# A change to a kernel

A Trainium2 kernel in Tile. Each change is traced through the code before it is run; then its result is given, and at the end why.

## The inputs

From the reference program:

~~~python
D_MODEL = 1024
BATCH = 1
SEQ = 512
DEPTH = 2
CTX_LEN = 256
GRID_W = 64
A_WIDTH = 512
A_GROUPS = 4
CHUNK = 128
B_HEADS = 8
B_QK_DIM = 64
B_V_DIM = 2 * B_QK_DIM
B_WIDTH = B_HEADS * B_V_DIM
QK_COLS = 2 * B_HEADS * B_QK_DIM
Q_BLOCK = 128
ROPE_THETA = 10000.0
C_WIDTH = 512
CONV_W = 3
N_BRANCH = 3
D_FF = 2816
EPS = 1e-6
A_U = 0
A_V = A_U + A_WIDTH
B_Q = A_V + A_WIDTH
B_K = B_Q + QK_COLS
B_V = B_K + QK_COLS
C_IN = B_V + B_WIDTH
GATE = C_IN + 3 * C_WIDTH
IN_COLS = GATE + N_BRANCH * D_MODEL
kernel_name = 'hybrid_sgu_diffattn_shortconv_dit'
_drawn_inputs = setup_inputs
def setup_inputs(seed: int = 0) -> dict:
    key = jax.random.key(seed)
    ks = jax.random.split(key, 32)
    D = D_MODEL
    def nrm(k, shape, scale):
        return jax.random.normal(k, shape, jnp.float32) * scale
    return {
        'x': nrm(ks[0], (BATCH, SEQ, D), 1.0),
        'c': nrm(ks[1], (BATCH, D), 1.0),
        'ctx': nrm(ks[2], (BATCH, CTX_LEN, D), 1.0),
        'c_ctx': nrm(ks[3], (D,), 1.0),
        'ada_w': nrm(ks[4], (DEPTH, D, 6 * D), 0.5 * D ** -0.5),
        'ada_b': nrm(ks[5], (DEPTH, 6 * D), 0.02),
        'norm1_g': 1.0 + nrm(ks[6], (DEPTH, D), 0.02),
        'norm2_g': 1.0 + nrm(ks[7], (DEPTH, D), 0.02),
        'w_in': nrm(ks[8], (DEPTH, D, IN_COLS), D ** -0.5),
        'sgu_ln_g': 1.0 + nrm(ks[9], (DEPTH, A_WIDTH), 0.02),
        'sgu_w': nrm(ks[10], (DEPTH, A_GROUPS, CHUNK, CHUNK), CHUNK ** -0.5),
        'sgu_b': 1.0 + nrm(ks[11], (DEPTH, A_GROUPS, CHUNK), 0.02),
        'q_norm_g': 1.0 + nrm(ks[12], (DEPTH, B_QK_DIM), 0.02),
        'k_norm_g': 1.0 + nrm(ks[13], (DEPTH, B_QK_DIM), 0.02),
        'lam_q1': nrm(ks[14], (DEPTH, B_QK_DIM), 0.1),
        'lam_k1': nrm(ks[15], (DEPTH, B_QK_DIM), 0.1),
        'lam_q2': nrm(ks[16], (DEPTH, B_QK_DIM), 0.1),
        'lam_k2': nrm(ks[17], (DEPTH, B_QK_DIM), 0.1),
        'subln_g': 1.0 + nrm(ks[18], (DEPTH, B_V_DIM), 0.02),
        'conv_w': nrm(ks[19], (DEPTH, CONV_W, C_WIDTH), CONV_W ** -0.5),
        'w_br_a': nrm(ks[20], (DEPTH, A_WIDTH, D), A_WIDTH ** -0.5),
        'w_br_b': nrm(ks[21], (DEPTH, B_WIDTH, D), B_WIDTH ** -0.5),
        'w_br_c': nrm(ks[22], (DEPTH, C_WIDTH, D), C_WIDTH ** -0.5),
        'w_out': nrm(ks[23], (DEPTH, D, D), D ** -0.5),
        'ffn_up': nrm(ks[24], (DEPTH, D, 2 * D_FF), D ** -0.5),
        'ffn_conv_w': nrm(ks[25], (DEPTH, CONV_W, 2 * D_FF), CONV_W ** -0.5),
        'ffn_conv_b': nrm(ks[26], (DEPTH, 2 * D_FF), 0.02),
        'ffn_down': nrm(ks[27], (DEPTH, D_FF, D), D_FF ** -0.5),
    }
def setup_inputs(seed=0):
    import zlib
    import numpy as np
    out = dict(_drawn_inputs(seed))
    spreads = {}
    factors = {'norm1_g': 4.613,
     'norm2_g': 17.838,
     'sgu_ln_g': 50.845,
     'sgu_b': 50.054,
     'q_norm_g': 32.15,
     'k_norm_g': 27.687,
     'lam_q1': 3.558,
     'lam_k1': 11.266,
     'lam_q2': 3.613,
     'lam_k2': 4.852,
     'subln_g': 200.0,
     'ffn_conv_b': 21.031}
    for name, (base, spread) in spreads.items():
        noise = np.random.default_rng([zlib.crc32(name.encode()), seed]).standard_normal(out[name].shape)
        drawn = base * np.exp(spread * noise) if base else spread * noise
        out[name] = __import__('jax').numpy.asarray(drawn.astype(out[name].dtype))
    for name, factor in factors.items():
        out[name] = (out[name] * factor).astype(out[name].dtype)
    return out
~~~

## The kernel

This version passes the check below. Parts that the changes do not touch are left out, as marked.

~~~python
import math
from contextlib import ExitStack
from itertools import islice
import numpy as np
import concourse.bass as bass
import concourse.tile as tile
from concourse import mybir
from concourse.masks import make_identity
F32 = mybir.dt.float32
F32R = mybir.dt.float32r
I32 = mybir.dt.int32
AF = mybir.ActivationFunctionType
ALU = mybir.AluOpType
AX = mybir.AxisListType
PSUM = bass.MemoryType.PSUM
DRAM = bass.MemoryType.DRAM
NL, NC, T, D = 512, 256, 768, 1024
# ... lines 18 to 30 left out
def weave(*gens):
    act = [[g, 0.0, float(tot)] for g, tot in gens]
    while act:
        act.sort(key=lambda e: e[1] / e[2])
        e = act[0]
        try:
            e[1] += next(e[0])
        except StopIteration:
            act.remove(e)
class Stream:
    def __init__(self, nc, dram, pool, rbufs, sbufs):
# ... lines 42 to 44 left out
        self.keys, self.loaded, self.split = [], 0, 0
# ... lines 46 to 50 left out
            t = self.pool.tile([128, 1024], F32, tag="wraw", bufs=self.rbufs, name="wraw")
# ... lines 52 to 54 left out
    def split_to(self, n):
        n = min(n, N_HALF)
        while self.split < n:
            i = self.split
# ... lines 59 to 62 left out
            self.nc.scalar.copy(hi, raw)
            self.lo_eng.tensor_tensor(lo, raw, hi.bitcast(F32), ALU.subtract)
            self.hl[i] = (hi, lo)
            self.split += 1
# ... lines 67 to 78 left out
        self.nc, self.dram, self.pool, self.bufs, self.limit = nc, dram, pool, bufs, 0
# ... lines 80 to 89 left out
        self.pool, self.bufs = pool, bufs
# ... lines 91 to 97 left out
class Net:
# ... lines 99 to 102 left out
    def rsqrt(self, pool, v, n, tag):
        y = pool.tile([128, n], F32, tag=tag + "y", bufs=1, name="rsy")
        t = pool.tile([128, n], F32, tag=tag + "t", bufs=1, name="rst")
        nv = pool.tile([128, n], F32, tag=tag + "n", bufs=1, name="rsn")
        self.rsqrt_in(y, v, t, nv)
        return y
    def rsqrt_in(self, y, v, t, nv):
        nc = self.nc
        nc.vector.tensor_scalar(y.bitcast(I32), v.bitcast(I32), 1, None, ALU.logical_shift_right)
        nc.vector.tensor_scalar(y.bitcast(I32), y.bitcast(I32), -1, 0x5F3759DF, ALU.mult, ALU.add)
        nc.vector.tensor_scalar(nv, v, -0.5, None, ALU.mult)
        for _ in range(3):
            nc.vector.tensor_tensor(t, y, y, ALU.mult)
            nc.vector.tensor_tensor(t, t, nv, ALU.mult)
            nc.vector.scalar_tensor_tensor(y, t, 1.5, y, ALU.add, ALU.mult)
    def split(self, hi, lo, x):
        self.nc.scalar.copy(hi, x)
        self.nc.vector.tensor_tensor(lo, x, hi.bitcast(F32), ALU.subtract)
    def gemm(self, w, ks, xs, segs, pss, c0=0, first=True, last=True):
# ... lines 122 to 124 left out
        for i, k in enumerate(ks):
# ... lines 126 to 129 left out
            for (o, m, _), ps in zip(segs, pss):
                nc.tensor.matmul(ps[:, :m], lhsT=hh, rhs=xh[:, o:o + m], start=st, stop=False)
                nc.tensor.matmul(ps[:, :m], lhsT=hh, rhs=xl[:, o:o + m], start=False, stop=False)
            for (o, m, _), ps in zip(segs, pss):
                nc.tensor.matmul(ps[:, :m], lhsT=hl, rhs=xh[:, o:o + m], start=False, stop=sp)
    def fm(self, key, ks=None, xs=None, segs=None, w=None, c0=0, ahead=True):
        segs = segs or self.segs
        w = w or self.ws.take(*key)
        pss = [self.mm.tile([128, 512], F32, tag="mm", name="mm") for _ in segs]
# ... lines 139 to 147 left out
    def ada_fin(self, cols, l, n):
        for s, c in enumerate(cols):
            self.nc.vector.tensor_tensor(self.mod[l][s][:, 4 * n:4 * n + 4], c,
                                         self.pc[l][:, PC_ADAB + 4 * n:PC_ADAB + 4 * n + 4], ALU.add)
    def ada_pe(self, l, n):
        nc = self.nc
        ps = self.ad.tile([128, 512], F32, tag="ad", name="ad")
# ... lines 155 to 164 left out
        nc.scalar.copy(rows, ps[0:2, :])
        yield 1000
        def fin():
            pt = self.ad.tile([128, 512], F32, tag="ad", name="ad")
            for i in range(4):
                nc.tensor.transpose(pt[:, 2 * i:2 * i + 2], rows[:, i * 128:(i + 1) * 128], self.ident[0:2, 0:2])
            pv = pt[:, 0:8].rearrange("p (i s) -> p s i", s=2)
            self.ada_fin([pv[:, s, :] for s in range(2)], l, n)
        yield fin
    def ada_dve(self, l, n):
# ... lines 175 to 177 left out
        for q in range(8):
# ... lines 179 to 181 left out
            for s in range(ns):
                sc = self.silu[:, q, s:s + 1]
                if q == 0:
                    nc.vector.tensor_scalar(acc[s], raw, sc, None, ALU.mult)
                else:
                    nc.vector.scalar_tensor_tensor(acc[s], raw, sc, acc[s], ALU.mult, ALU.add)
# ... lines 188 to 190 left out
        def fin():
            pt = self.ad.tile([128, 512], F32, tag="ad", name="ad")
            for s in range(ns):
                for i in range(4):
                    nc.tensor.matmul(pt[:, 4 * s + i:4 * s + i + 1], lhsT=acc[s][:, i * 128:(i + 1) * 128],
                                     rhs=self.ones[:, 0:1], start=True, stop=True)
            self.ada_fin([pt[:, 4 * s:4 * s + 4] for s in range(ns)], l, n)
        yield fin
    def ada_chunks(self, f, lst):
        pend = None
        for l, n in lst:
            for i, r in enumerate(f(l, n)):
                if pend and i == 1:
                    pend()
                    pend = None
                if callable(r):
                    pend = r
                else:
                    yield r
        if pend:
            pend()
        yield 500
# ... lines 213 to 217 left out
    def scales_set(self, sc, l, which, c0=0, c1=8):
        g = (PC_N1, PC_N2)[which]
        for s, (a, _) in enumerate(sc):
            self.nc.vector.scalar_tensor_tensor(a[:, c0:c1], self.mod[l][s][:, 24 * which + 8 + c0:24 * which + 8 + c1],
                                                1.0, self.pc[l][:, g + c0:g + c1], ALU.add, ALU.mult)
    def sq_acc(self, pool, k, x, o, m):
# ... lines 224 to 228 left out
        else:
            s = pool.tile([128, T], F32, tag="nsq", bufs=2, name="nsq")
            nc.scalar.activation(s[:, o:o + m], x, AF.Square)
            nc.vector.tensor_tensor(self.acc[:, o:o + m], self.acc[:, o:o + m], s[:, o:o + m], ALU.add)
    def norm_stat(self, o, m):
        nc = self.nc
        nb = m // 128
        ps = self.ad.tile([128, 512], F32, tag="ad", name="st")
        for b in range(nb):
            nc.tensor.matmul(ps[:, b:b + 1], lhsT=self.acc[:, o + b * 128:o + (b + 1) * 128],
                             rhs=self.ones[:, 0:1], start=True, stop=True)
        v = self.small.tile([128, nb], F32, tag=f"nv{nb}", bufs=2, name="nv")
        nc.vector.tensor_scalar(v, ps[:, 0:nb], 1.0 / D, EPS, ALU.mult, ALU.add)
        return self.rsqrt(self.small, v, nb, f"n{nb}")
    def norm_rows(self, dst, r, m):
        nc = self.nc
        ps = self.ad.tile([128, 512], F32, tag="ad", name="st")
        for b in range(m // 128):
            nc.tensor.matmul(ps[:, b * 128:(b + 1) * 128], lhsT=r[:, b:b + 1].to_broadcast([128, 128]),
                             rhs=self.ident, start=True, stop=True)
        nc.scalar.copy(dst, ps[:, :m])
    def norm_h(self):
        self.h = []
        for k in range(8):
            hh = self.slots.tile([128, T], F32R, tag=f"H{2 * k}", name="hh")
            hl = self.slots.tile([128, T], F32R, tag=f"H{2 * k + 1}", name="hl")
            self.h.append((hh, hl))
    def norm_apply(self, tmp, sc, xs, rb, seg, cut=8):
        nc = self.nc
        o, m, s = seg
        a, b = sc[s]
        def scaled(k):
            t = tmp()[:, :m]
            nc.vector.scalar_tensor_tensor(t, xs[k], a[:, k:k + 1], rb, ALU.mult, ALU.mult)
            return t
        t = None
        for k in range(8):
# ... lines 266 to 269 left out
            nc.vector.scalar_tensor_tensor(hl, t, b[:, k:k + 1], hh.bitcast(F32), ALU.add, ALU.subtract)
            t = t1
            yield
    def halves(self, pkeys, segs, evac):
        ws, pss = [], []
        def step(k, part, which=None):
            o = part[0]
            for i, key in enumerate(pkeys):
# ... lines 278 to 283 left out
                if len(pss[i]) == j:
                    pss[i].append(self.mm.tile([128, 512], F32, tag="mm", name="mm"))
# ... lines 286 to 297 left out
    def startup(self, xp, xt, load_x, pkeys, evac):
# ... lines 299 to 304 left out
        ada = self.ada_chunks(self.ada_pe, [(0, 0), (0, 2)])
        for k in range(8):
            next(ada)
            if len(xt) < 8:
                load_x()
            next(ada)
            for o, m, _ in (pa, pb):
# ... lines 312 to 316 left out
        for _ in ada:
            pass
        self.ws.split_to(2)
        sc = self.scales(0, 0)
        self.scales_set(sc, 0, 0, 0, 4)
# ... lines 322 to 328 left out
        ga, gb = (self.norm_apply(tmp, sc, [x[:, o:o + m] for x in xt], rb[:, o:o + m], (o, m, s), 4)
                  for o, m, s in (pa, pb))
        g1 = self.ada_chunks(self.ada_dve, [(0, 1)])
        g3 = self.ada_chunks(self.ada_pe, [(0, 3)])
        next(ga)
        for k in range(4):
            for _ in range(2):
                next(g1)
                next(g3)
            if k < 3:
                next(ga)
# ... lines 340 to 342 left out
        next(g3)
        for k in range(4):
            next(gb)
        for q in (g1, g3):
            for _ in q:
                pass
        self.scales_set(sc, 0, 0, 4, 8)
        next(ga)
        for k in range(4):
            step(k, pb)
        for k in range(4, 8):
            step(k, pa)
            next(ga if k < 7 else gb)
        for k in range(4, 8):
            if k > 4:
                next(gb)
# ... lines 359 to 364 left out
    def boundary(self, pool, l, which, xt, pkeys, segs, evac, tail, xb=None, tmpb=None):
        parts = self.parts()
        (ao, am, _), (bo, bm, _) = parts
        sc = self.scales(l, which)
        self.scales_set(sc, l, which)
# ... lines 370 to 379 left out
        for i, w in enumerate(ws):
            ps = self.mm.tile([128, 512], F32, tag="mm", name="mm")
            self.gemm(w, ks, xs, [parts[0]], [ps])
            resid(m0 + i, parts[0], ps)
        for i, w in enumerate(ws):
            ps = self.mm.tile([128, 512], F32, tag="mm", name="mm")
# ... lines 386 to 395 left out
        ga = self.norm_apply(tmp, sc, xa, rb[:, ao:ao + am], parts[0])
        next(ga)
        for k in range(8):
# ... lines 399 to 402 left out
            if k < 7:
                next(ga)
# ... lines 405 to 411 left out
        gb = self.norm_apply(tmp if both else tmpb, sc, [x[:, bo:bo + bm] for x in xt] if both else xb, rbb, parts[1])
        if both:
            for k in range(8):
                next(gb)
# ... lines 416 to 420 left out
    def attn_load(self, l):
        nc = self.nc
        rl = self.slots.tile([128, T], F32, tag="A7", name="rl")
        nc.gpsimd.dma_start(rl[:, 0:RW_N], self.d["rows"][l:l + 1, :].to_broadcast([128, RW_N]))
        cs = self.slots.tile([128, T], F32, tag="B0", name="cs")[:, 0:512].rearrange("p (i b c) -> p i b c", i=2, b=4)
        nc.gpsimd.dma_start(cs, self.d["rope"])
        return rl, cs
    def attn_setup(self, l, pool, rl, cs):
        nc = self.nc
        row = rl[:, 0:RW_N]
# ... lines 431 to 433 left out
        nc.vector.tensor_scalar(row[:, RW_QG:RW_QG + 64], row[:, RW_QG:RW_QG + 64], -0.125, None, ALU.mult)
        nc.vector.tensor_scalar(row[:, RW_QS:RW_QS + 64], row[:, RW_QS:RW_QS + 64], -0.125, None, ALU.mult)
        nc.vector.tensor_copy(self.gqk, row[:, 0:128].rearrange("p (q c) -> p q c", q=2))
        for i, (tab, r0) in enumerate(((self.cosg, RW_QG), (self.sing, RW_QS))):
            for q in range(2):
                for a in range(2):
                    nc.vector.tensor_tensor(
                        tab[:, q].rearrange("p (b a) c -> p b a c", a=2)[:, :, a, :], cs[:, i],
                        row[:, r0 + 64 * q:r0 + 64 * q + 64].unsqueeze(1).to_broadcast([128, 4, 64]), ALU.mult)
        lt = rl[:, 512:640].rearrange("p (i c) -> p i c", i=2)
        lam = row[:, RW_LAM:RW_LAM + 256].rearrange("p (i s c) -> p i s c", i=2, s=2)
        nc.vector.tensor_tensor(lt, lam[:, :, 0, :], lam[:, :, 1, :], ALU.mult)
        ls = pool.tile([128, 2], F32, tag="ls", name="ls")
        nc.vector.tensor_reduce(ls, lt, AX.X, ALU.add)
# ... lines 448 to 450 left out
        nc.vector.tensor_scalar(self.neglam, ls[:, 1:2], ls[:, 0:1], -lam_init, ALU.subtract, ALU.add)
    def qk_proj(self, l, h, pool, st):
# ... lines 453 to 455 left out
        zs = pool.tile([128, 2, 6, 128], F32, tag="zs", bufs=1, name="zs")
        ss = pool.tile([128, 3, 8], F32, tag="ss", bufs=1, name="ss")
        def stats(c):
            q0 = 0 if l == 0 or c < 2 else 1
            sq = pool.tile([128, 2, 256], F32, tag="rt", bufs=2, name="sq")
            nc.scalar.activation(sq[:, q0:], zs[:, q0:, 2 * c:2 * c + 2, :].rearrange("p q b c -> p q (b c)"), AF.Square)
            nc.vector.tensor_reduce(ss[:, c, 4 * q0:], sq[:, q0:].rearrange("p q (s c) -> p (q s) c", c=64), AX.X, ALU.add)
        for b in range(6 if l == 0 else 4):
            ps = self.mm.tile([128, 512], F32, tag="mm", name="mm")
# ... lines 465 to 474 left out
            if b == 5:
                self.ws.ahead()
            nc.scalar.copy(zs[:, :, b, :], ps[:, :256].rearrange("p (q c) -> p q c", q=2))
            if b % 2:
                stats(b // 2)
            yield 1300
        if l == 1:
            ps = self.mm.tile([128, 512], F32, tag="mm", name="mm")
            for k in range(8):
                hi, lo = (wa, wb)[k // 4]
                c = (k % 4) * 256 + 128
                hh, hl = self.h[k]
                nc.tensor.matmul(ps[:, :256], lhsT=hi[:, c:c + 128], rhs=hh[:, 512:768], start=(k == 0), stop=False)
                nc.tensor.matmul(ps[:, :256], lhsT=hi[:, c:c + 128], rhs=hl[:, 512:768], start=False, stop=False)
                nc.tensor.matmul(ps[:, :256], lhsT=lo[:, c:c + 128], rhs=hh[:, 512:768], start=False, stop=(k == 7))
                if k == 3:
                    yield 1300
# ... lines 492 to 504 stand in the diff
        ssf = st["ss"].rearrange("p c s -> p (c s)")
        if l == 1:
            nc.vector.memset(ssf[:, 16:20], 1.0)
        nc.vector.tensor_scalar(ssf, ssf, 1.0 / QD, EPS, ALU.mult, ALU.add)
        st["r"] = self.rsqrt(pool, ssf, 24, "qk")
    def qk_rope(self, l, c, pool, st):
        nc = self.nc
        q0 = 0 if l == 0 or c < 2 else 1
        nq = 2 - q0
        zn = st["zs"][:, q0:, 2 * c:2 * c + 2, :].rearrange("p q b (a e) -> p q (b a) e", a=2)
        rr = st["r"][:, 8 * c + 4 * q0:8 * c + 8].rearrange("p (q s) -> p q s", q=nq)
        nc.vector.tensor_tensor(zn, zn, rr.unsqueeze(3).to_broadcast([128, nq, 4, 64]), ALU.mult)
        yt = pool.tile([128, 2, 4, 64], F32, tag="ry", bufs=2, name="ry")
        y = yt[:, q0:]
        if c < 2:
            t2 = pool.tile([128, 2, 4, 64], F32, tag="rt", bufs=2, name="rt")
            cg, sg = self.cosg[:, :, 4 * c:4 * c + 4, :], self.sing[:, :, 4 * c:4 * c + 4, :]
            nc.vector.tensor_tensor(t2[:, :, :, 0:32], zn[:, :, :, 32:64], sg[:, :, :, 0:32], ALU.mult)
            nc.vector.tensor_tensor(t2[:, :, :, 32:64], zn[:, :, :, 0:32], sg[:, :, :, 32:64], ALU.mult)
            nc.vector.tensor_tensor(y, zn, cg, ALU.mult)
            nc.vector.tensor_tensor(y, y, t2, ALU.add)
        else:
            nc.vector.tensor_tensor(y, zn, self.gqk[:, q0:].unsqueeze(2).to_broadcast([128, nq, 4, 64]), ALU.mult)
        return yt, q0
    def qk_hl(self, yt, q0, pool):
        nc = self.nc
        qs = None
        if q0 == 0:
            qs = pool.tile([128, 4, 192], F32R, tag="qs", bufs=2, name="qs")
            nc.scalar.copy(qs.rearrange("p s (v e) -> p s v e", v=3)[:, :, 0::2, :],
                           yt[:, 0].unsqueeze(2).to_broadcast([128, 4, 2, 64]))
            nc.vector.tensor_tensor(qs[:, :, 64:128], yt[:, 0], qs[:, :, 0:64].bitcast(F32), ALU.subtract)
        ks = pool.tile([128, 4, 128], F32R, tag="ks", bufs=2, name="ks")
        nc.scalar.copy(ks[:, :, 0:64], yt[:, 1])
        nc.vector.tensor_tensor(ks[:, :, 64:128], yt[:, 1], ks[:, :, 0:64].bitcast(F32), ALU.subtract)
        return qs, ks
    def qk_tr(self, l, h, pool, st):
        nc = self.nc
        qT = pool.tile([128, 2, 2, T], F32R, tag="qT", bufs=1, name="qT")
        kT = [self.slots.tile([128, T], F32R, tag=f"B{1 + a}", name="kT") for a in range(2)]
        yield 500
        for c in range(3):
            qs, ks = st.pop(("rope", c))
            t0 = c * 256
            for v in range(3):
                if v < 2 and c == 2 and l == 1:
                    continue
                pt = self.mm.tile([128, 512], F32R, tag="mm", name="mmT")
                for a in range(2):
                    for b in range(2):
                        src = qs[:, 2 * b + a, 64 * v:64 * v + 128] if v < 2 else ks[:, 2 * b + a, :]
                        nc.tensor.transpose(pt[:, (2 * a + b) * 128:(2 * a + b + 1) * 128], src, self.identr)
                pf = pt.bitcast(F32)
                if v < 2:
                    nc.scalar.copy(qT[:, v, :, t0:t0 + 256], pf.rearrange("p (a t) -> p a t", a=2))
                else:
                    for a in range(2):
                        nc.scalar.copy(kT[a][:, t0:t0 + 256], pf[:, 256 * a:256 * a + 256])
# ... lines 563 to 568 left out
    def v_proj(self, l, h, pool, st):
        nc = self.nc
        w = self.ws.take("v", l, h)
        zv = self.slots.tile([128, T], F32, tag="B0", name="zv")
        for o, m, _ in ((0, 512, 0), (512, 256, 1)):
            ps = self.mm.tile([128, 512], F32, tag="mm", name="mm")
# ... lines 575 to 580 left out
            nc.scalar.copy(zv[:, o:o + m], ps[:, :m])
            yield 2.6 * m
        st["zv"] = zv
    def v_tr(self, l, h, pool, st):
# ... lines 585 to 589 left out
        for b0, nb in ((0, 4), (4, 2)):
            pt = self.mm.tile([128, 512], F32, tag="mm", name="mmT")
            for b in range(nb):
                nc.tensor.transpose(pt[:, b * 128:(b + 1) * 128], zv[:, (b0 + b) * 128:(b0 + b + 1) * 128], self.ident)
            pv = pt[:, :nb * 128].rearrange("p (b e) -> p b e", b=nb)
            nc.scalar.copy(vh[:, b0:b0 + nb, :], pv)
            nc.vector.tensor_tensor(vl[:, b0:b0 + nb, :], pv, vh[:, b0:b0 + nb, :].bitcast(F32), ALU.subtract)
            yield 430
    def c_first(self, key, pss, segs):
        _, l, b, i = key
        nc = self.nc
        if b == 1:
            self.cp[i] = self.slots.tile([128, T], F32, tag=("A4", "A5")[i], name="cp")
        for (o, m, _), ps in zip(segs, pss):
            p = self.cp[i][:, o:o + m]
            if b == 1:
                nc.scalar.copy(p, ps[:, :m])
            else:
                nc.vector.tensor_tensor(p, p, ps[:, :m], ALU.mult)
    def c_fill(self, l, pool, scr):
        nc = self.nc
        segs = self.segs
        n = sum(s[1] for s in segs)
        pc = self.pc[l]
        def half(b, i, evac, kind="c", mid=None):
            w = self.ws.take(kind, l, b, i) if kind == "c" else self.ws.take(kind, l, i)
            for o, m, _ in segs:
                ps = self.mm.tile([128, 512], F32, tag="mm", name="mm")
# ... lines 618 to 626 left out
        def mul(dst):
            def f(o, m, ps):
                nc.vector.tensor_tensor(dst[:, o:o + m], dst[:, o:o + m], ps[:, :m], ALU.mult)
            return f
        ps = self.cp
        def first(i):
            ps[i] = self.slots.tile([128, T], F32, tag="B7", name="cp")
            return half(1, i, lambda o, m, q: nc.scalar.copy(ps[i][:, o:o + m], q[:, :m]))
# ... lines 635 to 645 left out
        for i in range(N_VS):
            v = self.slots.tile([128, T], F32, tag=("B0", "B7")[i], name="vg")
            self.vg.append(v)
            yield half(0, i, lambda o, m, q: nc.scalar.copy(v[:, o:o + m], q[:, :m]), "vs")
    def scores(self, pool, st, t0, k0, nk):
# ... lines 651 to 666 left out
        for a in range(2):
            if nk > 256:
                nc.vector.tensor_reduce(mn[:, a:a + 1], ss[a], AX.X, ALU.min)
            if self.np % 3 < 2:
                pa = self.slots.tile([128, T], F32, tag=f"B{3 + 2 * (self.np % 3) + a}", name="pa")
# ... lines 672 to 678 left out
    def combine(self, p, sm, nk):
# ... lines 680 to 683 left out
        nc.vector.tensor_scalar(p[0][:, :nk], p[0][:, :nk], rc[:, 0:1], None, ALU.mult)
        nc.vector.tensor_tensor(c1, rc[:, 1:2], self.neglam, ALU.mult)
        nc.vector.scalar_tensor_tensor(p[1][:, :nk], p[1][:, :nk], c1, p[0][:, :nk], ALU.mult, ALU.add)
        return p[1]
    def to_at(self, st, a, nk, j, pool):
# ... lines 689 to 692 left out
        for b0 in range(0, nk // 128, 4):
            nb = min(4, nk // 128 - b0)
            pt = self.mm.tile([128, 512], F32, tag="mm", name="mmT")
            for b in range(nb):
                nc.tensor.transpose(pt[:, b * 128:(b + 1) * 128], a[:, (b0 + b) * 128:(b0 + b + 1) * 128], self.ident)
            pv = pt[:, :nb * 128].rearrange("p (b e) -> p b e", b=nb)
            dh = st["ah"][:, b0:b0 + nb, j * 128:j * 128 + 128]
            dl = st["al"][:, b0:b0 + nb, j * 128:j * 128 + 128]
            nc.scalar.copy(dh, pv)
            nc.vector.tensor_tensor(dl, pv, dh.bitcast(F32), ALU.subtract)
    def av(self, st, kt0, nkt, yb, t0):
        nc = self.nc
        po = self.mm.tile([128, 512], F32, tag="mm", name="mmT")
# ... lines 706 to 710 left out
        nc.scalar.copy(yb[:, t0:t0 + 256], po[:, :256])
    def attn(self, l, h, pool, st):
        yb = self.slots.tile([128, T], F32, tag=f"A{h}", name="yb")
# ... lines 714 to 718 left out
        sc, am = {}, {}
        for i in range(n + 4):
# ... lines 721 to 727 left out
            if i < n:
                sc[i] = self.scores(pool, st, *seq[i])
            if 0 <= i - 1 < n:
                am[i - 1] = self.combine(*sc.pop(i - 1))
            yield 1300
    def subln(self, l, pool):
        nc = self.nc
        segs = self.segs
        nb = sum(s[1] for s in segs) // 128
        n = nb * 128
        sq = {}
        zsel = pool.tile([128, T], F32R, tag="yk", name="zsel")
        nc.vector.memset(zsel.bitcast(F32)[:, 0:256], 0.0)
        nc.vector.memset(zsel.bitcast(F32)[:, 127:128], 1.0)
        def square(h):
            q = self.slots.tile([128, T], F32, tag=("B6", "B1")[h % 2], name="ssq")
            nc.scalar.activation(q[:, :n], self.yb[h][:, :n], AF.Square)
            hi = pool.tile([128, T], F32R, tag="yk", name="sqh")
            lo = pool.tile([128, T], F32R, tag="yk", name="sql")
            self.split(hi[:, :n], lo[:, :n], q[:, :n])
            sq[h] = hi, lo
        for h in range(3):
            square(h)
        yield 3700
        pss = [self.ad.tile([128, 512], F32, tag="ad", name="ssum") for _ in segs]
        for h in range(8):
            if h < 5:
                square(h + 3)
            for i, w in enumerate(sq.pop(h)):
                for (o, m, _), ps in zip(segs, pss):
                    nc.tensor.matmul(ps[:, :m], lhsT=zsel[:, 127 - h:255 - h], rhs=w[:, o:o + m],
                                     start=(h == 0 and i == 0), stop=(h == 7 and i == 1))
            yield 700
        v = pool.tile([128, T], F32, tag="yk", name="srs")
        for (o, m, _), ps in zip(segs, pss):
            nc.vector.tensor_scalar(v[0:8, o:o + m], ps[0:8, :m], 1.0 / VD, EPS, ALU.mult, ALU.add)
        yield 1500
        pt = self.ad.tile([128, 512], F32, tag="ad", name="ssum")
# ... lines 766 to 793 stand in the diff
            s = src[:, o:o + m] if srcs is None else srcs[i][:, :m]
            if bias is None:
                nc.scalar.activation(dst[:, o:o + m], s, AF.Identity, scale=w[1])
            else:
                nc.scalar.activation(dst[:, o:o + m], s, AF.Identity, scale=w[1], bias=bias)
            nc.vector.scalar_tensor_tensor(dst[:, o + 1:o + m], s[:, :m - 1], w[0], dst[:, o + 1:o + m],
                                           ALU.mult, ALU.add)
            nc.vector.scalar_tensor_tensor(dst[:, o:o + m - 1], s[:, 1:], w[2], dst[:, o:o + m - 1],
                                           ALU.mult, ALU.add)
    def load_c(self, l, pool, scr):
        n = sum(s[1] for s in self.segs)
        self.yc = []
        cl = []
        for i in range(4):
            c = self.slots.tile([128, T], F32, tag=f"B{i}", name="cl")
            self.nc.gpsimd.dma_start(c[:, :n], scr[i][:, :n])
            cl.append(c)
        yield 1000
        for i in range(4):
            c = cl[i]
            yh = pool.tile([128, T], F32R, tag="yk", name="yh")
            yl = pool.tile([128, T], F32R, tag="yk", name="yl")
            self.split(yh[:, :n], yl[:, :n], c[:, :n])
            self.yc.append((yh, yl))
            yield 1000
    def branch_a(self, l, pool):
        nc = self.nc
        segs = self.segs
        n = sum(s[1] for s in segs)
        nb = n // 128
        pc = self.pc[l]
        wst = pool.tile([128, 4, 128], F32, tag="wst", name="wst")
        nc.gpsimd.dma_start(wst, self.d["wst"][l])
        bb = pool.tile([128, 4, 128], F32, tag="bb", name="bb")
        nc.gpsimd.dma_start(bb, self.d["sgub"][l:l + 1].to_broadcast([128, 4, 128]))
        vg = self.vg
        for v in vg:
            nc.scalar.activation(v[:, :n], v[:, :n], AF.Gelu_apprx_tanh)
        for i in range(N_VS, 4):
            pv = self.fm(("vs", l, i))
            v = self.slots.tile([128, T], F32, tag=f"B{i}", name="vg")
            for (o, m, _), ps in zip(segs, pv):
                nc.scalar.activation(v[:, o:o + m], ps[:, :m], AF.Gelu_apprx_tanh)
            vg.append(v)
# ... lines 838 to 842 left out
        def ugate(g):
            pu = self.fm(("u", l, g))
            u = self.slots.tile([128, T], F32, tag=("B4", "B5")[g % 2], name="ug")
            for (o, m, _), ps in zip(segs, pu):
                nc.scalar.activation(u[:, o:o + m], ps[:, :m], AF.Gelu_apprx_tanh)
            us[g] = u
        ugate(0)
        yield 7800
        for b in range(nb):
            pt = self.mm.tile([128, 512], F32, tag="mm", name="mm")
            for i in range(4):
                nc.tensor.transpose(pt[:, i * 128:(i + 1) * 128], vg[i][:, b * 128:(b + 1) * 128], self.ident)
            nc.scalar.copy(vt[:, b, :], pt)
            st6 = pool.tile([128, 6], F32, tag="st6", bufs=2, name="st6")
            nc.vector.bn_stats(st6, vt[:, b, :])
            nc.vector.bn_aggr(mv[:, b, :], st6)
        ve = pool.tile([128, nb], F32, tag="ve", name="ve")
        nc.vector.tensor_scalar(ve, mv[:, 0:nb, 1], EPS, None, ALU.add)
        r = self.rsqrt(pool, ve, nb, "ln")
        for b in range(nb):
            nc.vector.tensor_scalar(vt[:, b, :], vt[:, b, :], mv[:, b, 0:1], r[:, b:b + 1], ALU.subtract, ALU.mult)
# ... lines 864 to 870 stand in the diff
                for b in range(m // 128):
                    nc.tensor.matmul(ps[:, b * 128:(b + 1) * 128], lhsT=vt[:, o // 128 + b, g * 128:(g + 1) * 128],
                                     rhs=wst[:, g, :], start=True, stop=True)
                nc.vector.scalar_tensor_tensor(
# ... lines 875 to 881 stand in the diff
            self.ya.append((yh, yl))
            if g == 0:
                lc = self.load_c(l, pool, self.cscr)
                next(lc)
            if g + 2 < 4:
                ugate(g + 2)
                yield 7800
        for _ in lc:
            pass
        yield 1300
    def gate(self, l, b, j, pool):
        nc = self.nc
        pg = self.fm(("g", l, b, j))
        s = pool.tile([128, T], F32, tag="t1", bufs=2, name="sg")
        for (o, m, _), ps in zip(self.segs, pg):
            nc.scalar.activation(s[:, o:o + m], ps[:, :m], AF.Sigmoid)
        return s
    def merge_ac(self, l, pool):
        nc = self.nc
        segs = self.segs
        n = sum(s[1] for s in segs)
        self.mp = []
# ... lines 904 to 917 stand in the diff
            self.mp.append(mp)
            yield 7800
    def merge_b(self, l, pool):
        nc = self.nc
        segs = self.segs
        n = sum(s[1] for s in segs)
        ybs = []
        for h in range(8):
            yh = pool.tile([128, T], F32R, tag="yk", name="ybh")
            yl = pool.tile([128, T], F32R, tag="yk", name="ybl")
            self.split(yh[:, :n], yl[:, :n], self.yb[h][:, :n])
            ybs.append((yh, yl))
        self.m = []
        for j in range(8):
            sb = self.gate(l, 1, j, pool)
            yield 7800
            pb = self.fm(("wb", l, j), xs=ybs)
            for (o, m, _), ps in zip(segs, pb):
                nc.vector.tensor_tensor(sb[:, o:o + m], sb[:, o:o + m], ps[:, :m], ALU.mult)
            nc.gpsimd.tensor_tensor(sb[:, :n], sb[:, :n], self.mp[j][:, :n], ALU.add)
            mh = self.slots.tile([128, T], F32R, tag=f"A{j}", name="mh")
            ml = self.slots.tile([128, T], F32R, tag=f"B{j}", name="ml")
            self.split(mh[:, :n], ml[:, :n], sb[:, :n])
            self.m.append((mh, ml))
            yield 7800
    def residual(self, dst, x, ps, g, j, seg):
        _, m, s = seg
        self.nc.vector.scalar_tensor_tensor(dst, ps[:, :m], self.mod[self.l][s][:, g + j:g + j + 1], x,
                                            ALU.mult, ALU.add)
# ... lines 947 to 963 left out
    def ffn(self, l, pool, resid):
        nc = self.nc
        segs = self.segs
        n = sum(s[1] for s in segs)
        pc = self.pc[l]
        for gi, (j0, j1) in enumerate(GROUPS):
            act = []
            for j in range(j0, j1):
# ... lines 972 to 981 left out
                def glu(cs=cs, i=j - j0):
                    nc.gpsimd.tensor_tensor(cs[1][:, :n], cs[1][:, :n], cs[0][:, :n], ALU.mult)
                    ah = self.slots.tile([128, T], F32R, tag=f"A{i}", name="ah")
                    al = self.slots.tile([128, T], F32R, tag=f"B{i}", name="al")
                    self.split(ah[:, :n], al[:, :n], cs[1][:, :n])
# ... lines 987 to 999 left out
    def run(self):
        tc, nc, d = self.tc, self.nc, self.d
        S_FULL, S_LAT = ((0, 512, 0), (512, 256, 1)), ((0, 512, 0),)
        def psum_all():
            es = ExitStack()
            self.ad = es.enter_context(tc.tile_pool(name="ad", bufs=2, space=PSUM))
            self.mm = es.enter_context(tc.tile_pool(name="mm", bufs=6, space=PSUM))
            return es
        def run(g):
            for _ in g:
                pass
        with tc.tile_pool(name="const", bufs=1) as const, tc.tile_pool(name="w", bufs=1) as wp, \
                tc.tile_pool(name="slots", bufs=1) as slots, tc.tile_pool(name="scr", bufs=1, space=DRAM) as scr:
            self.slots, self.small = slots, const
            cc = const.tile([128, 8, 2], F32, name="cc")
            nc.scalar.dma_start(cc, d["cc"])
            self.silu = const.tile([128, 8, 2], F32, name="silu")
            nc.scalar.activation(self.silu, cc, AF.Silu)
            self.ws = Stream(nc, d["w"], wp, 2, 3)
            self.ast = Raw(nc, d["ada"], None, 0)
            self.ident = const.tile([128, 128], F32, name="ident")
# ... lines 1021 to 1026 stand in the diff
            for l in range(2):
                t = const.tile([128, PC_N], F32, name=f"pc{l}")
                nc.scalar.dma_start(t, d["pcol"][l])
                self.pc.append(t)
                self.mod.append([const.tile([128, 48], F32, name=f"mod{l}{s}") for s in range(2)])
            xscr = scr.tile([8, 128, NL], F32, name="xscr")
            cscr = self.cscr = scr.tile([4, 128, T], F32, name="cscr")
            self.yb = [None] * 8
            xpool = tc.tile_pool(name="x0", bufs=1)
            xp = xpool.__enter__()
            xt = []
            mmp = psum_all()
            def load_x():
                t = xp.tile([128, T], F32, tag=f"x{len(xt)}", name="x")
                nc.sync.dma_start(t, d["xT"][len(xt)])
                xt.append(t)
            self.segs = S_FULL
# ... lines 1044 to 1046 left out
            ada_m = {0: [(0, n) for n in range(4, 12)], 1: [(1, n) for n in range(4, 12)]}
            ada_f = {0: [(1, n) for n in range(4)], 1: []}
            for l in range(2):
# ... lines 1050 to 1056 left out
                self.segs, self.l = segs, l
                cgen = self.c_fill(l, lambda: ap, cscr)
                mmp.close()
                xpool.__exit__(None, None, None)
                with tc.tile_pool(name="attn", bufs=1) as ap, tc.tile_pool(name="pmm", bufs=4, space=PSUM) as self.mm, \
                        tc.tile_pool(name="ps", bufs=2, space=PSUM) as self.sp:
                    self.ws.lo_eng = nc.gpsimd
                    st = [dict() for _ in range(8)]
                    def fill(count):
                        while count:
                            g = next(cgen, None)
                            if g is None:
                                return
                            yield from g
                            count -= 1
                    chalf = 7800 if l == 0 else 5200
                    def project(h):
# ... lines 1074 to 1079 stand in the diff
                        y = self.qk_rope(l, 0, ap, st[h])
                        yield next(vp)
                        st[h]["rope", 0] = self.qk_hl(*y, ap)
                        yield from vp
                        y = self.qk_rope(l, 1, ap, st[h])
                        yield from fill(1)
                        st[h]["rope", 1] = self.qk_hl(*y, ap)
                        yield from self.qk_tr(l, h, ap, st[h])
                    cost = 23500 + chalf + 6800
                    p0 = project(0)
                    if gb:
                        for _ in range(8):
                            next(gb)
                            next(p0)
                    self.attn_setup(l, ap, *tabs)
                    run(p0)
                    run(self.v_tr(l, 0, ap, st[0]))
                    for h in range(8):
                        a = self.attn(l, h, ap, st[h]), 20200 if l == 0 else 15200
                        if h < 7:
                            weave(a, (project(h + 1), cost))
                            run(self.v_tr(l, h + 1, ap, st[h + 1]))
                        else:
                            weave(a, (fill(99), (1 + N_VS) * chalf))
                self.ws.lo_eng = nc.vector
                mmp = psum_all()
                lam_init = 0.8 - 0.6 * math.exp(-0.3 * l)
                self.subg = const.tile([128, 1], F32, tag="subg", bufs=1, name="subg")
                nc.vector.tensor_scalar(self.subg, self.pc[l][:, PC_SUB:PC_SUB + 1], 1.0 - lam_init, None, ALU.mult)
                with tc.tile_pool(name="yk", bufs=16) as yk:
                    class PP:
                        def __init__(self, tmp):
                            self.tmp = tmp
                        def tile(self, shape, dt, tag=None, bufs=None, name=None):
                            if tag == "yk":
                                return yk.tile(shape, dt, tag=tag, name=name)
                            return self.tmp.tile(shape, dt, tag=tag, bufs=bufs or 1, name=name)
                    with tc.tile_pool(name="tmpa", bufs=1) as tmp:
                        pp = PP(tmp)
                        weave((self.branch_a(l, pp), 62000 - 7800 * N_VS), (self.subln(l, pp), 20000))
                    with tc.tile_pool(name="tmpb", bufs=1) as tmp:
                        pp = PP(tmp)
                        def merge():
# ... lines 1123 to 1129 stand in the diff
                n = sum(s[1] for s in self.segs)
                for k in range(8):
                    t = xp.tile([128, T], F32, tag=f"x{k}", name="x")
                    nc.gpsimd.dma_start(t[:, :n], d["xT"][k] if l == 0 else xscr[k])
                    xt.append(t)
                tail = self.w_out(l, xp, xt)
                with tc.tile_pool(name="ff", bufs=1) as fp:
                    def evac(key, pss):
                        self.pre[key[2:]] = self.up(fp, l, *key[2:], pss)
                    self.boundary(xp, l, 1, xt, [("up", l, 0, 0), ("up", l, 1, 0), ("up", l, 0, 1)], self.segs, evac, tail)
                    xb = []
                    def resid(mt, s, ps, last, l=l):
                        o, m, _ = s
                        x = y = xt[mt][:, o:o + m]
                        if last and l == 0 and o:
                            if not xb:
                                for tag in ("A6", "B6", "B7"):
                                    t = slots.tile([128, T], F32, tag=tag, name="xb")
# ... lines 1148 to 1157 left out
                    weave((self.ffn(l, fp, resid), 530000),
                          (self.ada_chunks(self.ada_dve, ada_f[l]), 10000 * len(ada_f[l]) + 1000))
# ... lines 1160 to 1263 left out
~~~

## The check

Each version is built for the chip and then run in the instruction-level simulator with its race detector on. The run must end, and the outputs must be finite and agree with the reference within bounds. A version can fail by a data race, a semaphore race, a deadlock, NaN or inf, wrong values, a read of memory that it has not written, or a refusal by the build. The simulator fills memory that was never written with NaN and refuses most reads of bytes that still belong to an earlier tile. Tile gives a tile its slot at its first write; tiles of one tag take their slots in the order in which the code first writes them, while other ready work may be reordered; a deadlock over slots is found when the kernel is built. The race detector takes semaphore waits and drains, with what follows from them, as order. Queue order serves between TensorE's matmuls and transposes, except in the row-tile case below; on another engine it does not order a compute instruction's write after an earlier compute instruction's read, whatever the distance. It also counts as data races, when nothing orders them, two engines on one PSUM bank and 32-partition quadrant, reads included; two matmuls from different row tiles of one tiling mode into one bank and quadrant; and two Pool instructions in which different Q7 cores both read or both write the same 16 partitions, the cores being counted from each operand's start partition. A wait on an engine's compute instruction covers its earlier compute instructions. Most reads of SBUF or PSUM bytes last written under another tensor's name are refused, padding included.

## Change 1, to the kernel above

~~~diff
--- before.py
+++ after.py
@@ -492,13 +492,14 @@
             self.ws.ahead()
             kc = pool.tile([128, 2, 4, 64], F32, tag="ry", bufs=2, name="kc").rearrange("p q s c -> p (q s c)")[:, :256]
             nc.scalar.copy(kc, ps[:, :256])
+            def kc_tr():
+                pt = self.mm.tile([128, 512], F32, tag="mm", name="mmT")
+                for b in range(2):
+                    nc.tensor.transpose(pt[:, b * 128:(b + 1) * 128], kc[:, b * 128:(b + 1) * 128], self.ident)
+                nc.scalar.copy(zs[:, 1, 4:6, :], pt[:, :256].rearrange("p (b c) -> p b c", b=2))
+                stats(2)
+            st["kc"] = kc_tr
             yield 1300
-            pt = self.mm.tile([128, 512], F32, tag="mm", name="mmT")
-            for b in range(2):
-                nc.tensor.transpose(pt[:, b * 128:(b + 1) * 128], kc[:, b * 128:(b + 1) * 128], self.ident)
-            nc.scalar.copy(zs[:, 1, 4:6, :], pt[:, :256].rearrange("p (b c) -> p b c", b=2))
-            stats(2)
-            yield 300
         st["zs"], st["ss"] = zs, ss
     def qk_norm(self, l, h, pool, st):
         nc = self.nc
@@ -766,28 +767,32 @@
         for b in range(nb):
             nc.tensor.transpose(pt[:, b * 8:b * 8 + 8], v[0:8, b * 128:(b + 1) * 128], self.ident[0:8, 0:8])
         v2 = pool.tile([128, T], F32, tag="yk", name="srs")
-        vv, y, t, nv = (v2[:, 64 * i:64 * i + 8 * nb] for i in range(4))
+        vv, w, t, nv = (v2[:, 64 * i:64 * i + 8 * nb] for i in range(4))
+        y = v2[:, 256:256 + 40 * nb].rearrange("p (b c) -> p b c", c=40)
+        nc.vector.memset(y, 0.0)
         nc.vector.tensor_copy(vv, pt[:, 0:8 * nb])
-        self.rsqrt_in(y, vv, t, nv)
+        self.rsqrt_in(w, vv, t, nv)
+        for c in (0, 32):
+            nc.vector.tensor_copy(y[:, :, c:c + 8], w.rearrange("p (b c) -> p b c", c=8))
         yield 3500
-        rh = pool.tile([128, T], F32R, tag="yk", name="rh")
-        rl = pool.tile([128, T], F32R, tag="yk", name="rl")
+        rr = self.slots.tile([128, T], F32R, tag="B7", name="rr")
         for o, m, _ in segs:
             pt = self.ad.tile([128, 512], F32, tag="ad", name="ssum")
             for b in range(m // 128):
-                c = o // 16 + 8 * b
-                nc.tensor.transpose(pt[0:8, b * 128:(b + 1) * 128], y[:, c:c + 8], self.ident)
-            self.split(rh[0:8, o:o + m], rl[0:8, o:o + m], pt[0:8, :m])
-        yield 2500
+                nc.tensor.transpose(pt[0:40, b * 128:(b + 1) * 128], y[:, o // 128 + b, :], self.ident)
+            nc.scalar.copy(rr[0:40, o:o + m], pt[0:40, :m])
+            nc.vector.tensor_tensor(rr[32:40, o:o + m], pt[32:40, :m], rr[32:40, o:o + m].bitcast(F32), ALU.subtract)
+        self.rr = rr
+    def subln_apply(self):
+        nc = self.nc
         for h in range(8):
-            sel = self.identr[0:8, h:h + 1].to_broadcast([8, 128])
-            for o, m, _ in segs:
+            sel = self.sel2[0:40, h:h + 1].to_broadcast([40, 128])
+            for o, m, _ in self.segs:
                 ps = self.mm.tile([128, 512], F32, tag="mm", name="mm")
-                nc.tensor.matmul(ps[:, :m], lhsT=sel, rhs=rh[0:8, o:o + m], start=True, stop=False)
-                nc.tensor.matmul(ps[:, :m], lhsT=sel, rhs=rl[0:8, o:o + m], start=False, stop=True)
+                nc.tensor.matmul(ps[:, :m], lhsT=sel, rhs=self.rr[0:40, o:o + m], start=True, stop=True)
                 nc.vector.scalar_tensor_tensor(self.yb[h][:, o:o + m], self.yb[h][:, o:o + m], self.subg,
                                                ps[:, :m], ALU.mult, ALU.mult)
-            yield 700
+            yield 15000
     def conv(self, dst, src, w, bias, segs, srcs=None):
         nc = self.nc
         for i, (o, m, _) in enumerate(segs):
@@ -864,7 +869,7 @@
         ugate(1)
         yield 7800
         for g in range(4):
-            mx = self.slots.tile([128, T], F32, tag=("B6", "B7")[g % 2], name="mx")
+            mx = self.slots.tile([128, T], F32, tag=("B6", "B1")[g % 2], name="mx")
             lng = pc[:, PC_LNG + g:PC_LNG + g + 1]
             for o, m, _ in segs:
                 ps = self.mm.tile([128, 512], F32, tag="mm", name="mm")
@@ -875,7 +880,7 @@
                     mx[:, o:o + m].rearrange("p (b c) -> p b c", c=128), ps[:, :m].rearrange("p (b c) -> p b c", c=128),
                     lng, bb[:, g, :].unsqueeze(1).to_broadcast([128, m // 128, 128]), ALU.mult, ALU.add)
             u = us.pop(g)
-            nc.gpsimd.tensor_tensor(mx[:, :n], mx[:, :n], u[:, :n], ALU.mult)
+            (nc.gpsimd if g < 2 else nc.vector).tensor_tensor(mx[:, :n], mx[:, :n], u[:, :n], ALU.mult)
             yh = pool.tile([128, T], F32R, tag="yk", name="yh")
             yl = pool.tile([128, T], F32R, tag="yk", name="yl")
             self.split(yh[:, :n], yl[:, :n], mx[:, :n])
@@ -904,14 +909,14 @@
         for j in range(8):
             sa = self.gate(l, 0, j, pool)
             yield 7800
+            sc = self.gate(l, 2, j, pool)
+            yield 7800
             w = self.ws.take("wac", l, j)
             pa = self.fm(None, ks=[0, 1, 2, 3], xs=self.ya, w=w, c0=0)
             mp = self.slots.tile([128, T], F32, tag=f"B{j}", name="mp")
             for (o, m, _), ps in zip(segs, pa):
                 nc.vector.tensor_tensor(mp[:, o:o + m], sa[:, o:o + m], ps[:, :m], ALU.mult)
             pcx = self.fm(None, ks=[0, 1, 2, 3], xs=self.yc, w=w, c0=4)
-            yield 7800
-            sc = self.gate(l, 2, j, pool)
             for (o, m, _), ps in zip(segs, pcx):
                 nc.vector.tensor_tensor(sc[:, o:o + m], sc[:, o:o + m], ps[:, :m], ALU.mult)
             nc.gpsimd.tensor_tensor(mp[:, :n], mp[:, :n], sc[:, :n], ALU.add)
@@ -1021,6 +1026,8 @@
             make_identity(nc, self.ident)
             self.identr = const.tile([128, 128], F32R, name="identr")
             nc.scalar.copy(self.identr, self.ident)
+            self.sel2 = const.tile([40, 8], F32R, name="sel2")
+            nc.vector.tensor_tensor(self.sel2, self.ident[0:40, 0:8], self.ident[0:40, 32:40], ALU.add)
             self.ones = const.tile([128, 128], F32, name="ones")
             nc.vector.memset(self.ones, 1.0)
             self.pc, self.mod = [], []
@@ -1074,6 +1081,9 @@
                         yield from self.qk_proj(l, h, ap, st[h])
                         vp = self.v_proj(l, h, ap, st[h])
                         yield next(vp)
+                        if l:
+                            st[h]["kc"]()
+                            yield next(vp)
                         self.qk_norm(l, h, ap, st[h])
                         yield next(vp)
                         yield next(vp)
@@ -1123,7 +1133,7 @@
                             yield from self.merge_ac(l, pp)
                             yield from self.merge_b(l, pp)
                         self.ast.start(tmp, len(ada_m[l]), 2, nc.gpsimd)
-                        weave((merge(), 312000), (self.ada_chunks(self.ada_dve, ada_m[l]), 9000 * len(ada_m[l]) + 1000))
+                        weave((merge(), 312000), (self.subln_apply(), 312000), (self.ada_chunks(self.ada_dve, ada_m[l]), 9000 * len(ada_m[l]) + 1000))
                 xpool = tc.tile_pool(name=f"x{l + 1}", bufs=1)
                 xp = xpool.__enter__()
                 xt = []
~~~

### Trace

1. The diff in order.
 - `qk_proj` (l = 1): the `kc` transposes, the copy to `zs[:, 1, 4:6, :]` and `stats(2)` move into closure `kc_tr`. One yield of 300 goes.
 - `subln`: `w` replaces `y` as the rsqrt output. A zeroed `y` of 40 columns per block is added in `v2`. `rr` (slot B7) replaces `rh`/`rl`.
 - `subln_apply`: one K = 40 matmul per segment, cost 15000 per head, run beside merge.
 - `branch_a`: `mx` moves from tags B6/B7 to B6/B1, and the product for g >= 2 moves to VectorE.
 - `merge_ac`: the second gate comes earlier.
 - `run`: `sel2` [40, 8] in const.
 - `project`: `kc_tr` call and one more `next(vp)` for l = 1.
 - The merge weave has a third member.

2. Does the deferred `kc` lose its slot? It has tag "ry" with bufs=2. Between its ScalarE copy and `kc_tr` only the first `v_proj` step runs in this project. The next "ry" tile is `yt` in `qk_rope`, after the call. `stats(2)` writes `ss[:, 2, 4:]` before `qk_norm` memsets columns 16 to 20 and reads all 24. The closure's `self.mm` pool is still the attention pool. Nothing is unwritten there.

3. Can the fifth `next(vp)` for l = 1 exhaust the generator? Two yields are printed, and the passing code already takes four before `yield from vp`, so lines 575 to 580 hold more yields. Their number is not printed. This stays an unseen line and carries no finding.

4. Numbers in `subln`, n = 768, nb = 6. `vv`, `w`, `t`, `nv` take 48 columns each at 0, 64, 128, 192. `y` takes 256 to 496, inside T = 768. The memset zeroes all 240 columns; the copies then fill columns 0:8 and 32:40 of each block. `y[:, o // 128 + b, :]` is block 0..3 in segment 0 and 4..5 in segment 1. The transpose gives 40 output partitions, all defined.

5. Is `rr` right? ScalarE writes rows 0:40 with the rounded value. VectorE then overwrites 32:40 with `pt[32:40]` minus the rounded value. Both inputs start at partition 32, one in PSUM and one in SBUF, and output and SBUF input coincide element for element. Rows 8:32 are zeros. `sel2` column h is `ident[0:40, h] + ident[0:40, 32+h]`, with ones at rows h and 32+h. The product is therefore hi + lo of head h on all 128 output rows. Both inputs of the `sel2` add start at partition 0, and `make_identity` fills `ident` before. The values close.

6. B7 after the change. `rr` is first written at the end of `subln`, and its last read is head 7 in `subln_apply`, at own cost 7 * 15000 = 105000. The next B7 tile is `mp` for j = 7, at merge cost 7 * 23400 + 15600 = 179400. Both members are scaled by 312000, so the last read is traced well before. The `yb` products likewise finish before `merge_b` splits `yb`, at 8 * 23400 = 187200. Moving `mx` off B7 is what lets `rr` live there.

7. Tag B1, which `mx` now takes for g = 1 and g = 3. Who else uses it in this phase? `square` uses ("B6", "B1")[h % 2], `load_c` uses `tag=f"B{i}"` for i = 0..3, and in the merge `merge_ac` uses it for `mp` and `merge_b` for `ml`, each at j = 1. The slots pool has bufs=1, so each tag has one slot and a new tile needs the previous one released by its last reader.

8. Order by hand in `branch_a`.
 - g = 0: `mx` takes B6. After `self.ya.append`, `lc = self.load_c(l, pool, self.cscr)` and `next(lc)` run. The generator goes to its first `yield 1000`, past the whole loop with `self.nc.gpsimd.dma_start(c[:, :n], scr[i][:, :n])`. Four `cl` tiles are now first written, in B0, B1, B2 and B3.
 - g = 1: `mx` has tag B1. Its first write is the `scalar_tensor_tensor` from `ps`, and it must wait until `cl[1]` is released.
 - g = 2: B6 again. g = 3: B1 again.
 - After the g loop: `for _ in lc: pass`. Only here does `self.split(yh[:, :n], yl[:, :n], c[:, :n])` read `cl[1]`.

9. Can the scheduler rescue this by hoisting the split of `cl[1]` ahead of `mx` g = 1? That split's outputs `yh`, `yl` have tag "yk", and tiles of one tag are first written in code order. The code's earlier "yk" tiles include `ya[1]`'s pair, whose first write is `self.split(yh[:, :n], yl[:, :n], mx[:, :n])` with the g = 1 `mx`. So the `cl[1]` split comes after `ya[1]`'s, which needs `mx` g = 1, which needs B1 free, which needs the `cl[1]` split. The ring closes whatever the timing, and the 16 yk buffers do not help, since order and not count binds. With the old tag, g = 1 used B7, outside B0..B3, and the ring did not exist.

10. Could `cl[1]` instead take B1 after both `mx` tiles? Slot order on one tag follows the first writes in code: `cl[1]` at g = 0, `mx` at g = 1. No other statement advances `lc` in between; the lines after `if g == 0` only call `ugate` and yield. The weave cannot help either, since the order is inside one generator. The left-out lines 838 to 842 precede the g loop and cannot advance an `lc` that does not exist yet.

11. Remaining places. The VectorE product for g >= 2 has two SBUF inputs from partition 0 and is legal. In `merge_ac`, "t1" has bufs=2 and holds `sa` and `sc` of one j; the next j's `sa` follows the last read of the old `sa`, and `sc` ends in the GpSimd add before the next `sc`. `merge_b`'s `sb` follows in the same order. No ring there.

12. Weighing: the value and lifetime questions for `rr`, `sel2`, `kc` and the merge gates close. The B1 ring in steps 8 and 9 is independent of schedule, occurs already for l = 0, and is found when slots are assigned during the build, before any simulation. The forecast is a slot deadlock between `mx` of g = 1 and `cl[1]`.

Verdict before the run: it deadlocks (chance of passing: 3 in 100).

### Result

The version deadlocked.

~~~text
DeadlockException: Deadlock detected!
Tile wraw_6781 (needed by I-6782, InstDMACopy from kernel.py::52) is waiting for a slot of tag 'wraw' (without tag= or offset=, a tile's tag is its name) of pool 'w' (bufs=2); all of that tag's slots are held by wraw_6586, wraw_6693.
Tile mx_6711 (needed by I-6717, InstTensorScalarPtr from kernel.py::879) is waiting for a slot of tag 'B1' of pool 'slots' (bufs=1); all of that tag's slots are held by cl_6633.
Tile mm_6803 (needed by I-6804, InstMatmult from kernel.py::877) is waiting for a slot of tag 'mm' (without tag= or offset=, a tile's tag is its name) of pool 'mm' (bufs=6); all of that tag's slots are held by mm_6712, mm_6718, mm_6727, mm_6728, mm_6787, mm_6793.
If the tiles on a line above must be live at the same time, raise bufs= for their tag or give some of them another tag.
  line 1270, in kernel: net = build(nc, SHAPES)
  line 1176, in build: with tile.TileContext(nc) as tc:
~~~

## Trying a fix

Steps 8 and 9 found it: mx_6711, needed by I-6717 at line 879, is the g = 1 `mx`; cl_6633 holds B1, the only slot (bufs=1). The changed `mx` tag is the fault. The wraw and mm waits likely queue behind it.

~~~diff
--- before.py
+++ after.py
@@ -870,5 +870,5 @@
         yield 7800
         for g in range(4):
-            mx = self.slots.tile([128, T], F32, tag=("B6", "B1")[g % 2], name="mx")
+            mx = self.slots.tile([128, T], F32, tag="B6", name="mx")
             lng = pc[:, PC_LNG + g:PC_LNG + g + 1]
             for o, m, _ in segs:
~~~

All four `mx` tiles now share B6. Each waits only for the previous one's split into `ya`, which stands earlier in the code and needs no `cl` tile, so the ring is gone and B7 stays free for `rr`. No space is added. The remaining risk is a second fault that the build stop hid: the K = 40 product, the longer life of `rr`, or the deferred `kc` step. The traced values and lifetimes of these close. Chance of passing: 84 in 100.

The patched version passed the check.

The run confirms that with `mx` on B6 the version builds and passes; it was not run on a chip. The patch cures the fault and gives up the two-slot alternation of `mx`. The forecast's "Each waits only for the previous one's split" is false for g = 0, whose B6 follows the `ssq` tiles of `square`. Taking `cl[1]` off B1 in `load_c` would also break this ring, given a tag that is free there.

## Why change 1 failed

The rule: by the account of Tile under "The check", tiles of one tag are first written in code order; and a slot stays held until its tile's last use. A tile may therefore not wait on a slot whose last reader is ordered behind that same tile. In the passing kernel `mx` alternated B6 and B7, tags that `load_c` never uses, and that protected `cl[1]`.

On a chip. The build stops while the instructions are being ordered, so no program exists and nothing reaches a chip.

The trace in hindsight. Steps 7 to 9 decided it, and they hold. The count of 179400 for `mp` j = 7 against 105000 for head 7 recomputes, as do columns 256 to 496 for `y`. Step 3 rested on left-out lines of `v_proj`, and said so. The patched version keeps that call and passes, so the fifth `next(vp)` is not a fault, and the doubts over `rr`, `sel2` and `kc` close as well. The trace named no second fault, and the run shows none.

To carry over. When a tile is moved to another tag, list the tiles of that tag that the code first writes earlier, those of a generator advanced in between included. Check that no last reader whose end the moved tile must wait for depends on the moved tile, for example through data or through the code order of another tag, such as that of the outputs of `split`.
